# A change to a kernel

A Trainium2 kernel in raw Bass. Each change is traced through the code before it is run; then its result is given, and at the end why.

## The inputs

From the reference program:

~~~python
D_MODEL = 1024
BATCH = 1
SEQ = 512
DEPTH = 2
DEC_BATCH = 1
DEC_SEQ = 64
PAST_LEN = 256
CHUNK = 64
EPS = 1e-6
ROPE_THETA = 10000.0
D_FF = 2816
NEG = -1e30
MLP_CHUNK = 128
A_GROUPS = 4
A_GDIM = 64
A_WIDTH = A_GROUPS * A_GDIM
B_HEADS = 8
B_KV_HEADS = 2
B_HEAD_DIM = 64
B_GROUP = B_HEADS // B_KV_HEADS
B_Q = B_HEADS * B_HEAD_DIM
B_KV = B_KV_HEADS * B_HEAD_DIM
WINDOW = 128
C_HEADS = 4
C_Q_LORA = 384
C_KV_LORA = 128
C_NOPE = 64
C_ROPE = 32
C_V = 64
MLA_Q_BLOCK = 128
SPLIT_SIZES = (A_WIDTH, A_WIDTH, B_Q, B_KV, B_KV, C_Q_LORA, C_KV_LORA, C_ROPE)
D_IN = sum(SPLIT_SIZES)
D_MIX = A_WIDTH + B_Q + C_HEADS * C_V
kernel_name = "hymba_chunk_stream_encoder_step"
_drawn_inputs = setup_inputs
def setup_inputs(seed: int = 0) -> dict:
    key = jax.random.key(seed)
    ks = iter(jax.random.split(key, 32))
    def nrm(shape, scale):
        return jax.random.normal(next(ks), shape, jnp.float32) * scale
    def gain(shape):
        return 1.0 + nrm(shape, 0.02)
    swa_c = min(WINDOW, PAST_LEN)
    return {
        "x_prompt": nrm((BATCH, SEQ, D_MODEL), 1.0),
        "x_sample": nrm((DEC_BATCH, DEC_SEQ, D_MODEL), 1.0),
        "cache_swa_k": nrm((DEPTH, DEC_BATCH, swa_c, B_KV_HEADS, B_HEAD_DIM), 1.0),
        "cache_swa_v": nrm((DEPTH, DEC_BATCH, swa_c, B_KV_HEADS, B_HEAD_DIM), 1.0),
        "cache_mla_ckv": nrm((DEPTH, DEC_BATCH, PAST_LEN, C_KV_LORA), 1.0),
        "cache_mla_kpe": nrm((DEPTH, DEC_BATCH, PAST_LEN, C_ROPE), 1.0),
        "norm_ffn1": gain((DEPTH, D_MODEL)),
        "w1_gate": nrm((DEPTH, D_MODEL, D_FF), D_MODEL ** -0.5),
        "w1_up": nrm((DEPTH, D_MODEL, D_FF), D_MODEL ** -0.5),
        "w1_down": nrm((DEPTH, D_FF, D_MODEL), D_FF ** -0.5),
        "norm_mix": gain((DEPTH, D_MODEL)),
        "w_in": nrm((DEPTH, D_MODEL, D_IN), D_MODEL ** -0.5),
        "cm_w_s": nrm((DEPTH, A_GROUPS, MLP_CHUNK, MLP_CHUNK), MLP_CHUNK ** -0.5),
        "cm_b": 1.0 + nrm((DEPTH, A_GROUPS, MLP_CHUNK), 0.1),
        "swa_sink": nrm((DEPTH, B_HEADS), 0.5),
        "mla_norm_q": gain((DEPTH, C_Q_LORA)),
        "mla_w_uq": nrm((DEPTH, C_Q_LORA, C_HEADS * (C_NOPE + C_ROPE)), C_Q_LORA ** -0.5),
        "mla_w_uk": nrm((DEPTH, C_HEADS, C_KV_LORA, C_NOPE), C_KV_LORA ** -0.5),
        "mla_w_uv": nrm((DEPTH, C_HEADS, C_KV_LORA, C_V), C_KV_LORA ** -0.5),
        "mla_norm_kv": gain((DEPTH, C_KV_LORA)),
        "w_out": nrm((DEPTH, D_MIX, D_MODEL), D_MIX ** -0.5),
        "norm_ffn2": gain((DEPTH, D_MODEL)),
        "w2_gate": nrm((DEPTH, D_MODEL, D_FF), D_MODEL ** -0.5),
        "w2_up": nrm((DEPTH, D_MODEL, D_FF), D_MODEL ** -0.5),
        "w2_down": nrm((DEPTH, D_FF, D_MODEL), D_FF ** -0.5),
        "norm_final": gain((D_MODEL,)),
    }
def setup_inputs(seed=0):
    import zlib
    import numpy as np
    out = dict(_drawn_inputs(seed))
    spreads = {}
    factors = {'norm_ffn1': 4.591,
     'swa_sink': 64.0,
     'mla_norm_q': 8.0,
     'mla_norm_kv': 2.875,
     'norm_ffn2': 5.832,
     'norm_final': 7.832,
     'cache_swa_k': 4.142,
     'cache_swa_v': 3.46,
     'cache_mla_ckv': 6.667,
     'cache_mla_kpe': 8.0,
     'cm_b': 4.206}
    for name, (base, spread) in spreads.items():
        noise = np.random.default_rng([zlib.crc32(name.encode()), seed]).standard_normal(out[name].shape)
        drawn = base * np.exp(spread * noise) if base else spread * noise
        out[name] = __import__('jax').numpy.asarray(drawn.astype(out[name].dtype))
    for name, factor in factors.items():
        out[name] = (out[name] * factor).astype(out[name].dtype)
    return out
~~~

## The kernel

This version passes the check below. Parts that the changes do not touch are left out, as marked.

~~~python
from contextlib import ExitStack
import concourse.bass as bass
import numpy as np
from concourse import mybir
F32 = mybir.dt.float32
F32R = mybir.dt.float32r
ACT = mybir.ActivationFunctionType
ALU = mybir.AluOpType
AX_X = mybir.AxisListType.X
P = 128
D_MODEL, D_FF, DEPTH = 1024, 2816, 2
SEQ, DEC = 512, 64
NT = SEQ + DEC
HALF = NT // 2
# ... lines 15 to 214 left out
        for engine, name in evacuated(prior):
# ... lines 216 to 252 left out
def build(nc, a, outs):
    ctx = ExitStack()
    with ctx:
# ... lines 256 to 279 left out
        sq_sum = sb("sq_sum", [P, NT])
# ... lines 281 to 388 left out
        ps = [ctx.enter_context(nc.psum_tensor(f"pair{p}", [P, 2, 512], F32)) for p in range(4)]
# ... lines 390 to 406 left out
        const_made, gains_T, gains_ready = sem("const_made"), sem("gains_transposed"), sem("gains_ready")
# ... lines 408 to 718 left out
        def _(act):
# ... lines 720 to 1000 left out
            def mixing(layer):
# ... lines 1002 to 1014 left out
                for step in MIX:
# ... lines 1016 to 1030 left out
                    if kind == "z":
                        dve_did(act, layer, f"{step}.0")
                        if arg == "ckv":
                            emit(nc.scalar.activation(sq_sum[:, :], ckvT[:, :], ACT.Square), "z:ckv.0")
                            copy(ckvT[:, :], ckvT[:, :], "z:ckv.1", scale=gains[:, bass.ds(layer + G_KV, 1)])
                        else:
                            c = int(arg[2:])
                            dst = sq_tmp if c == 0 else sq_sum
# ... lines 1039 to 1178 left out
        def _(pe):
# ... lines 1180 to 1201 left out
            def gate_up(layer, w, x_count):
# ... lines 1203 to 1244 left out
                def mean_square():
                    pe.wait_ge(sq_added, 2 * KD * layer + 1)
                    sum_quarters(ALONE, 1, [sq_sum])
# ... lines 1248 to 1405 left out
            def mixing(layer):
                s = ZIN
                for step in MIX:
# ... lines 1409 to 1437 left out
                    elif kind == "sumx":
                        pe.wait_ge(sq_added, 2 * KD * layer + (KD + 1))
                        mm = mean_of(sq_sum, p)
                    elif kind in ("sumkv", "sumq"):
                        src = {"sumkv": sq_sum, "sumq": sq_tmp}[kind]
# ... lines 1443 to 1507 left out
                        W = sum(n for _, n in keys)
                        for j in range(2):
                            r = slice(64 * j, 64 * j + 64)
                            nc.tensor.matmul(ps[p][0:nq, j, 0:W], qnT[pair][r, t0:t0 + nq], knT[pair][r, SEQ:KEYS] if i == 4 else knT[pair][r, 0:W],
                                             start=True, stop=False)
                        for k_pe, at0, col, n in ((ckpeT, 0, 0, PAST), (kpeT, SEQ, PAST, DEC)) if i == 4 else ((kpeT, 0, 0, W),):
                            for j in range(2):
                                r = slice(32 * (2 * pair + j), 32 * (2 * pair + j) + 32)
                                mm = nc.tensor.matmul(ps[p][0:nq, j, col:col + n], qpT[r, t0:t0 + nq], k_pe[r, at0:at0 + n],
                                                      start=False, stop=col + n == W)
                    elif kind in ("T", "MT"):
                        i, _, t0, nq, keys = (swa_unit if kind == "T" else mla_unit)(arg)
                        heads, wide = (4, 256) if kind == "T" else (2, 512)
                        w = 512 if kind == "T" else 2 * nq
                        stand_alone(pe)
                        for k, (tile, n) in enumerate(keys):
                            for j in range(heads):
                                mm = nc.tensor.transpose(flat(p)[0:n, k * w + j * nq:k * w + (j + 1) * nq],
                                                         probs[0:nq, j * wide + k * P:j * wide + k * P + n], ident[0:nq, 0:nq])
                    elif kind == "O":
                        i, jj, t0, nq, keys = swa_unit(arg)
                        for k, (tile, n) in enumerate(keys):
                            for g in range(2):
                                r = slice(64 * g, 64 * g + 64)
                                v = cv[:, r] if tile < 0 else v_tok[0:n, tile, r]
                                mm = nc.tensor.matmul(ps[p][r, 0, 0:2 * nq], v, probsT[buffer_of(step)][0:n, k * 512 + 2 * g * nq:k * 512 + 2 * (g + 1) * nq],
                                                      start=k == 0, stop=k == len(keys) - 1)
                    elif kind == "vc":
                        stand_alone(pe)
                        for n, t in enumerate(((0, 1, 2, 3), (4, 5, 6))[arg]):
                            keys = ckvT[:, t * P:(t + 1) * P] if t < 4 else cT[:, (t - 3) * P:(t - 2) * P] if t < 6 else ckvT[:, SEQ:NT]
                            rows = DEC if t == 6 else P
                            mm = nc.tensor.matmul(flat(p)[0:rows, n * 256:(n + 1) * 256], keys, wuv[:, :, :].rearrange("p h v -> p (h v)"), start=True, stop=True)
                    elif kind == "MO":
                        i, pair, t0, nq, keys = mla_unit(arg)
                        for k, (tile, n) in enumerate(keys):
                            row = tile if i < 4 else (4, 5, 6)[k]
                            for j in range(2):
                                c = slice((2 * pair + j) * C_V, (2 * pair + j + 1) * C_V)
                                mm = nc.tensor.matmul(ps[p][64 * j:64 * j + 64, 0, 0:nq], vc_tok[0:n, row, c],
                                                      probsT[buffer_of(step)][0:n, (2 * k + j) * nq:(2 * k + j + 1) * nq],
                                                      start=k == 0, stop=k == len(keys) - 1)
                    elif kind == "A":
                        mm = product(p, [(*tile_w(s, 4 * k + arg % 4), mh[:, k, :], ml[:, k, :]) for k in range(2)])
                    elif kind == "B":
                        mm = product(p, [(*tile_w(s, 2 * k + arg % 2), mh[:, 2 + k, :], ml[:, 2 + k, :]) for k in range(4)])
                    mm.then_inc(slot_used if step in SLOT_ENDS else pe_step, 1)
            def c_part(layer):
                for m in range(KD):
                    s, c = CC + m // 4, m % 4
                    if c == 0:
                        low_in(layer, s)
                    if m < 4:
                        for engine, name in evacuated(last_in_pair(MIX, m)):
                            (act_did if engine == "scalar" else dve_did)(pe, layer, name)
                    if m == 0:
                        dve_did(pe, layer, max((f"MO:{n}.0" for n in range(UNITS)), key=DVE_STEPS.index))
                    if m >= 4:
                        pe.wait_ge(h_ready, updates(layer, 1) + (m - 3))
                    tiles = [(*tile_w(s, 4 * k + c), mh[:, 6 + k, :], ml[:, 6 + k, :]) for k in range(2)]
                    mm = product(m % 4, tiles)
                    mm.then_inc(slot_used if c == 3 else c_part_done, 1)
            def x_transposes(m):
                if m == 3:
                    pe.wait_ge(gains_ready, 1)
                if m >= 4:
                    pe.wait_ge(h_ready, m - 1)
                for t, (t0, n) in enumerate(TILES):
                    if t == 0 and m % 2 == 0:
                        pe.wait_ge(x_in[m // 2], 2 * 16)
                    if t == 4 and m == 0:
                        pe.wait_ge(x_pad, 1)
                    dst = ps[X_PAIR[m]][:, 0, t * P:(t + 1) * P] if t < 4 else ps[X_PAIR[m]][:, 1, 0:P]
                    mm = nc.tensor.transpose(dst, x_tok[:, t, m * P:(m + 1) * P], ident[:, :])
                mm.then_inc(xT_done, 1)
            pe.wait_ge(const_made, 2)
            for n in range(3):
                nc.tensor.matmul(ps[0][:, 0, 0:HALF], sq_sum[:, 0:P], sq_sum[:, 0:HALF], start=True, stop=True)
            pe.wait_ge(ident_in, 16)
            pe.wait_ge(gain_rows_in, 16)
# ... lines 1588 to 1593 stand in the diff
                dst = ps[t % 4][0:n, m // 4, (m % 4) * P:(m % 4 + 1) * P]
                return nc.tensor.transpose(dst, y_in[:, m, t0:t0 + n], ident[:, :])
            def square_sum(t, src, first, end):
                t0, n = TILES[t]
                pair, bank = SUMS_AT[t]
                return nc.tensor.matmul(ps[pair][0:n, bank, HALF + t:HALF + t + 1], src[:, t0:t0 + n], mean_d[:, 0:1], start=first, stop=end)
            def early_tokens():
                pe.wait_ge(h_ready, last - 1)
                pe.wait_ge(y_ready, KD - 1)
                pe.wait_ge(last_h, 1)
                pe.wait_ge(sq_added, 2 * KD * DEPTH)
                pe.wait_ge(sq_made, last)
                for t in range(2):
                    square_sum(t, sq_sum, True, False)
                    mm = square_sum(t, sq_tmp, False, True)
                mm.then_inc(sum_done, 1)
                pe.wait_ge(y_ready, KD)
                for t in range(2):
                    for m in range(KD):
                        mm = y_chunk(t, m)
                    mm.then_inc(y_done, 1)
            for layer in range(DEPTH):
                gate_up(layer, 0, updates(layer, -1))
                down(layer, 0, F1D, 0)
                mixing(layer)
                c_part(layer)
                gate_up(layer, 1, updates(layer, 1))
                down(layer, 1, F2D, 2, early_tokens if layer + 1 == DEPTH else None)
            for m in range(KD - 1):
                y_chunk(2, m)
            pe.wait_ge(root_done, 4 * DEPTH + 1)
            pe.wait_ge(y_left, 2)
            pe.wait_ge(y_right, 2)
            for t in (2, 3, 4):
                square_sum(t, sq_sum, True, False)
            for m in range(KD - 1):
                y_chunk(4, m)
            pe.wait_ge(last_h, 2)
            for m in range(KD // 2, KD - 1):
                y_chunk(3, m)
            pe.wait_ge(sq_made, last + 1)
            for t in (2, 3, 4):
                mm = square_sum(t, sq_tmp, False, True)
            mm.then_inc(sum_done, 1)
            pe.wait_ge(y_ready, KD + 1)
            y_chunk(2, KD - 1).then_inc(y_done, 1)
            y_chunk(4, KD - 1)
            y_chunk(3, KD - 1)
            pe.wait_ge(root_done, 4 * DEPTH + 4)
            for m in range(KD // 2):
                mm = y_chunk(3, m)
            mm.then_inc(y_done, 2)
        @block.vector
        def _(dve):
            def absorb_low(m, count, x_count, gain_col):
                gain = gains[:, gain_col:gain_col + 1] if isinstance(gain_col, int) else gains[:, bass.ds(gain_col, 1)]
                dve.wait_ge(h_ready, count + 1)
                dve.wait_ge(xh_ready, x_count + 1)
                nc.vector.scalar_tensor_tensor(out=xl[:, m, :], in0=h[:, m, :], scalar=gain, in1=xh[:, m, :].bitcast(F32),
                                               op0=ALU.mult, op1=ALU.subtract).then_inc(x_ready, 1)
            def add_square(made, added):
                dve.wait_ge(sq_made, made + 1)
                dve.wait_ge(sq_added, added + 1)
                nc.vector.tensor_tensor(sq_sum[:, :], sq_sum[:, :], sq_tmp[:, :], ALU.add).then_inc(sq_added, 1)
            def add_out(m, p, scale):
                nc.vector.scalar_tensor_tensor(out=two_h(m), in0=halves(p), scalar=scale, in1=two_h(m),
                                               op0=ALU.mult, op1=ALU.add).then_inc(h_ready, 1)
            def add_down(ph, m, count):
                scratch = down_acc[:, 0:2, :]
                if m:
                    dve.wait_ge(h_part, H_PARTS * ph + (m if m < 5 else 6 if m == 5 else 8))
                if m >= 3:
                    dve.wait_ge(h_ready, count + (2, 4, 5, 6, 7)[m - 3])
                nc.vector.scalar_tensor_tensor(out=scratch, in0=halves(DOWN_PAIR[m]), scalar=0.5, in1=two(rms[:, :]),
                                               op0=ALU.mult, op1=ALU.mult).then_inc(out_scaled, 1)
                dve.wait_ge(out_scaled, ph * KD + (m + 1))
                if m >= 5:
                    dve.wait_ge(h_part, H_PARTS * ph + (m + 1))
                    dve.wait_ge(h_ready, count + m)
                ins = nc.vector.tensor_tensor(two_h(m), scratch, two_h(m), ALU.add)
# ... lines 1674 to 1765 left out
            def clear_sum(count):
                nc.vector.memset(sq_sum[:, :], 0.0).then_inc(cleared, 1)
# ... lines 1768 to 2089 left out
            def mixing(layer):
# ... lines 2091 to 2105 left out
                for step in MIX:
# ... lines 2107 to 2115 left out
                    if kind == "z":
# ... lines 2117 to 2131 left out
                        if arg.startswith("cq"):
# ... lines 2133 to 2137 left out
                            if c:
                                if c == 2:
                                    own("z:cq1.2")
                                emit(nc.vector.tensor_tensor(sq_tmp[:, :], sq_tmp[:, :], sq_sum[:, :], ALU.add), names[2])
# ... lines 2142 to 2262 left out
            nc.vector.memset(sq_sum[:, :], 0.0).then_inc(const_made, 1)
# ... lines 2264 to 2372 left out
~~~

## The check

Each version is built for the chip and then run in the instruction-level simulator with its race detector on. The run must end, and the outputs must be finite and agree with the reference within bounds. A version can fail by a data race, a semaphore race, a deadlock, NaN or inf, wrong values, a read of memory that it has not written, or a refusal by the build. The simulator fills memory that was never written with NaN and refuses most reads of bytes that still belong to an earlier tile.

## Change 1, to the kernel above

~~~diff
--- before.py
+++ after.py
@@ -1588,6 +1588,8 @@
             nc.tensor.transpose(ps[3][:, 1, 0:EARLY_ROWS], g_rows[0:EARLY_ROWS, :], ident[0:EARLY_ROWS, 0:EARLY_ROWS]).then_inc(gains_T, 1)
             for m in range(6):
                 x_transposes(m)
+                for n in range(2 if m == 1 else 0):
+                    nc.tensor.matmul(ps[2][:, n, 0:HALF], sq_sum[:, 0:P], sq_sum[:, 0:HALF], start=True, stop=True)
             last = updates(DEPTH, 0)
             def y_chunk(t, m):
                 t0, n = TILES[t]
~~~

### Trace

1. The diff has one hunk. Inside `for m in range(6)`, after `x_transposes(1)` returns, two matmuls go onto the tensor queue. For n=0 and n=1 they write `ps[2][:, n, 0:HALF]`, which is pair 2, banks 0 and 1, and they read `sq_sum[:, 0:P]` and `sq_sum[:, 0:HALF]`. No semaphore, tile or shape is added.

2. Trip count: `range(2 if m == 1 else 0)` gives 0 trips at m=0, 2 at m=1 and 0 at m=2 to 5. The inner name `n` is not read afterwards in this loop, and `x_transposes` binds its own.

3. Operand legality: HALF is 576/2 = 288. The output is 128 × 288 fp32, 1152 of a bank's 2048 bytes. The stationary operand is 128 × 128 and the moving operand 128 × 288, both F32 in SBUF. This is the form of the earlier `ps[0][:, 0, 0:HALF]` matmuls, and the Trainium skill's limit of 512 fp32 columns per matmul is kept.

4. Is `sq_sum` written before it is read? `nc.vector.memset(sq_sum[:, :], 0.0).then_inc(const_made, 1)` covers the tile, and `pe.wait_ge(const_made, 2)` stands earlier on the same queue. The count 2 takes in a second increment on an unprinted line; the three existing matmuls read the same columns behind that wait.

5. Does pair 2 hold live data after m=1? The gain transposes use `ps[3][:, 1, 0:EARLY_ROWS]` and the existing matmuls use `ps[0]`. The table `X_PAIR` is not printed, so it must be inferred. Trips m=0 to 3 have no wait for an evacuated pair, which fits four distinct pairs. m=3 waits `gains_ready`, which fits pair 3. m=4 waits `h_ready` 3 and m=5 waits 4: these fit reuse of the pairs of chunks 2 and 3. The reading 0, 1, 2, 3, 2, 3 fits every wait. Pair 2 is then first used by m=2, after the new matmuls.

6. On that reading, m=2 writes bank 0 columns 0 to 511 and bank 1 columns 0 to 127, over the zeros. Both writers are the tensor engine, and the Trainium skill states that MATMULs start and complete in program order. No reader of pair 2 is due before `xT_done` reaches 3, incremented by the last m=2 transpose. Bank 1 columns 128 to 287 keep finite zeros, and `start=True` on later groups clears the bits for the bank and quadrants.

7. Can another engine write `sq_sum` while the new matmuls read it? The older matmuls precede every `xT_done` increment; the new ones follow increments 1 and 2. A writer released by chunk 0 or 1 alone would therefore race. The printed writers are the memset, `add_square`, `clear_sum` and the "z" steps of mixing.

8. How often does `add_square` run for the input chunks? Each call increments `sq_added` once. `mean_square` waits `2 * KD * layer + 1`, which is 1 for layer 0 and 17 for layer 1, and "sumx" waits `KD + 1` = 9 for layer 0. Before the end, `early_tokens` waits 32, which is 1+8+8+8+7 with the last chunk taken from `sq_tmp`. So the input phase accounts for one count of `sq_added`, at most one `add_square`.

9. If that count is an `add_square`, it has to complete the sum in `sq_sum`, since `sum_quarters(ALONE, 1, [sq_sum])` follows the wait for 1. A complete sum needs chunk 7, which is transposed after m=5 on the same in-order queue, hence after the new matmuls complete. Partial sums before it would go elsewhere; the call sites are on left-out lines, so this rests on the counts.

10. `clear_sum` and the "z" steps: a clear before the first mean would repeat the initial memset, and clearing belongs after the sum is read. The "z" steps belong to mixing, after the first down projection. Neither falls beside m=1 on the printed counts.

11. Waiting: the new instructions wait on nothing and increment nothing. `mm.then_inc(xT_done, 1)` is issued inside `x_transposes`, so no count moves and no cycle can arise. The zeros reach no output.

12. Weighing: the riskiest access is the read of `sq_sum` after `xT_done` has reached 2. If the count of one in `pe.wait_ge(sq_added, 2 * KD * layer + 1)` is an `add_square`, its write comes after chunk 7. Pair 2 is closed by the m=4 and m=5 waits on `h_ready`. The forecast is a pass, with a data race on `sq_sum` as the remaining possibility.

Verdict before the run: it passes the check (chance of passing: 73 in 100).

### Result

The version passed the check. It also gave the right result on a Trainium2 chip.

## Why change 1 passed

A near version failed with a data race:

~~~text
PsumBankConflict: PSUM bank conflict (core 0): Activation READ(pair3) and the earlier PE WRITE(pair3) both use PSUM bank 7, partitions 0-31, and nothing orders them: the earlier instruction is PE instruction #16 and engine Activation is only synchronized with PE instructions through #4.
Prior Instruction I-3990 :  PE Matmult out=[dt.float32@pair3_set+640:[[1024, 128], [1, 288]]] in=[dt.float32@sq_sum_set:[[576, 128], [1, 288]], dt.float32@sq_sum_set:[[576, 128], [1, 128]]] start_tensor_calc=True stop_tensor_calc=True tile_size=(128, 128) tile_position=(0, 0) 
[cut]
~~~

From that version to this one:

~~~diff
--- before.py
+++ after.py
@@ -1589,6 +1589,6 @@
             for m in range(6):
                 x_transposes(m)
-                for n in range((0, 2, 0, 1, 0, 0)[m]):
-                    nc.tensor.matmul(ps[2 + n][:, 1, P:P + HALF], sq_sum[:, 0:P], sq_sum[:, 0:HALF], start=True, stop=True)
+                for n in range(2 if m == 1 else 0):
+                    nc.tensor.matmul(ps[2][:, n, 0:HALF], sq_sum[:, 0:P], sq_sum[:, 0:HALF], start=True, stop=True)
             last = updates(DEPTH, 0)
             def y_chunk(t, m):
~~~

The easiest place to break was the choice of PSUM pair. Just before the loop, the gain transpose writes `ps[3][:, 1, 0:EARLY_ROWS]` and increments `gains_T`; the tensor queue waits for `gains_ready` only inside `x_transposes(3)`.

The near version wrote `ps[2 + n][:, 1, P:P + HALF]` at m=1. With n=1 that is pair 3, offset 512+128 = 640, the message's `pair3_set+640`, bank 7. Counting the three first matmuls, the gain transpose, five transposes for each of m=0 and m=1 and the n=0 matmul, this is PE instruction #16. Activation was ordered only through #4, the gain transpose. Its read is likely the gains evacuation; the cut message does not show that instruction. Columns apart did not help: the message's rule, and the Trainium skill's PSUM page, is bank by quadrant.

This version writes `ps[2][:, n, 0:HALF]`, n=0 and 1, so no new matmul touches pair 3 before `pe.wait_ge(gains_ready, 1)`. No printed line gives pair 2 an earlier reader, and the next tensor writes there follow in program order, which the skill states for MATMULs. `pe.wait_ge(const_made, 2)` covers the zeroed `sq_sum`, so nothing wrong in value is read.

The trace in hindsight. Steps 5 and 6 decided it: the gain transpose is in pair 3, and the new writes are in pair 2 ahead of the later tensor writes.

Step 12 is false in "Pair 2 is closed by the m=4 and m=5 waits on `h_ready`". Those waits come after the m=1 matmuls on the queue and cannot order them; on step 5's own reading the m=5 wait guards pair 3. Pair 2 is closed by having no earlier reader and by tensor program order.

Step 5's `X_PAIR` order is a guess from the waits. Steps 8 to 10 rest on left-out call sites, including where chunks 6 and 7 are transposed. The clean run settles, for the simulator's race detector, the doubt over a writer of `sq_sum`.

To carry over. When filler matmuls are added to a tensor queue, check for each PSUM bank they write whether another engine may still be reading any column of it, and whether the wait that covers that read stands before or after them.
